# A change to a kernel

A Trainium2 kernel in Tile. Each change is traced through the code before it is run; then its result is given, and at the end why.

## The inputs

From the reference program:

~~~python
D_MODEL = 1024
BATCH = 1
SEQ = 2048
DEPTH = 1
CTX_LEN = 256
GRID_W = 64
N_HEADS = 8
HEAD_DIM = 64
D_ATT = N_HEADS * HEAD_DIM
WIN_ROWS_MAX = 8
WIN_COLS = 16
D_CONV = 512
CONV_WIDTH = 31
N_GROUPS = 4
EXPERTS_PER_GROUP = 8
N_EXPERTS = N_GROUPS * EXPERTS_PER_GROUP
TOP_K_IN_GROUP = 2
D_EXPERT = 512
MOE_BLOCK = 128
NORM_EPS = 1e-6
NEG_INF = -1e30
Q0 = 0
K0 = Q0 + D_ATT
V0 = K0 + D_ATT
GLU0 = V0 + D_ATT
GA0 = GLU0 + 2 * D_CONV
GB0 = GA0 + D_MODEL
D_IN = GB0 + D_MODEL
kernel_name = "hybrid_natten_conformer_hmoe_dit"
_drawn_inputs = setup_inputs
def setup_inputs(seed: int = 0) -> dict:
    key = jax.random.key(seed)
    ks = jax.random.split(key, 25)
    L, D = DEPTH, D_MODEL
    def nrm(k, shape, s):
        return jax.random.normal(k, shape, jnp.float32) * s
    return {
        "x": nrm(ks[0], (BATCH, SEQ, D), 1.0),
        "c": nrm(ks[1], (BATCH, D), 1.0),
        "ctx": nrm(ks[2], (BATCH, CTX_LEN, D), 1.0),
        "c_ctx": nrm(ks[3], (D,), 1.0),
        "w_mod": nrm(ks[4], (L, D, 6 * D), 0.5 * D ** -0.5),
        "b_mod": nrm(ks[5], (L, 6 * D), 0.01),
        "norm_mix": 1.0 + nrm(ks[6], (L, D), 0.02),
        "w_in": nrm(ks[7], (L, D, D_IN), D ** -0.5),
        "rpb": nrm(ks[8], (L, N_HEADS, 2 * WIN_ROWS_MAX - 1, 2 * WIN_COLS - 1), 0.1),
        "w_att_out": nrm(ks[9], (L, D_ATT, D), D_ATT ** -0.5),
        "conv_w": nrm(ks[10], (L, CONV_WIDTH, D_CONV), CONV_WIDTH ** -0.5),
        "conv_b": nrm(ks[11], (L, D_CONV), 0.01),
        "conv_ln_g": 1.0 + nrm(ks[12], (L, D_CONV), 0.02),
        "conv_ln_b": nrm(ks[13], (L, D_CONV), 0.01),
        "w_conv_out": nrm(ks[14], (L, D_CONV, D), D_CONV ** -0.5),
        "w_o": nrm(ks[15], (L, D, D), D ** -0.5),
        "norm_ffn": 1.0 + nrm(ks[16], (L, D), 0.02),
        "w_router_group": nrm(ks[17], (L, D, N_GROUPS), D ** -0.5),
        "b_router_group": nrm(ks[18], (L, N_GROUPS), 0.01),
        "w_router_expert": nrm(ks[19], (L, D, N_EXPERTS), D ** -0.5),
        "b_router_expert": nrm(ks[20], (L, N_EXPERTS), 0.01),
        "w_exp_gate": nrm(ks[21], (L, N_EXPERTS, D, D_EXPERT), D ** -0.5),
        "w_exp_up": nrm(ks[22], (L, N_EXPERTS, D, D_EXPERT), D ** -0.5),
        "w_exp_down": nrm(ks[23], (L, N_EXPERTS, D_EXPERT, D), D_EXPERT ** -0.5),
        "final_norm": 1.0 + nrm(ks[24], (D,), 0.02),
    }
def setup_inputs(seed=0):
    import zlib
    import numpy as np
    out = dict(_drawn_inputs(seed))
    spreads = {}
    factors = {'ctx': 3.399,
     'b_mod': 5.087,
     'norm_mix': 8.0,
     'rpb': 8.0,
     'conv_b': 8.0,
     'conv_ln_g': 8.0,
     'conv_ln_b': 8.0,
     'norm_ffn': 4.938,
     'b_router_group': 8.0,
     'b_router_expert': 8.0,
     'final_norm': 2.852}
    for name, (base, spread) in spreads.items():
        noise = np.random.default_rng([zlib.crc32(name.encode()), seed]).standard_normal(out[name].shape)
        drawn = base * np.exp(spread * noise) if base else spread * noise
        out[name] = __import__('jax').numpy.asarray(drawn.astype(out[name].dtype))
    for name, factor in factors.items():
        out[name] = (out[name] * factor).astype(out[name].dtype)
    return out
~~~

## The kernel

This version passes the check below. Parts that the changes do not touch are left out, as marked.

~~~python
from contextlib import ExitStack
import concourse.bass as bass
import concourse.tile as tile
from concourse import mybir
F32 = mybir.dt.float32
F32R = mybir.dt.float32r
BF16 = mybir.dt.bfloat16
I32 = mybir.dt.int32
AF = mybir.ActivationFunctionType
OP = mybir.AluOpType
AX = mybir.AxisListType
PSUM = bass.MemoryType.PSUM
DRAM = bass.MemoryType.DRAM
S, D, CTX = 2048, 1024, 256
H, HD = 8, 64
NE, DE = 32, 512
NCH, CW = 4, 512
# ... lines 18 to 23 stand in the diff
WR = (0, 4, 12, 20)
# ... lines 25 to 30 stand in the diff
    return ap.bitcast(F32)
class Net:
    def __init__(self, ctx, tc, I, out, scratch):
        self.ctx, self.tc, self.nc = ctx, tc, tc.nc
        self.I, self.out, self.scratch = I, out, scratch
        nc = tc.nc
        self.V, self.A, self.P, self.T, self.SY = nc.vector, nc.scalar, nc.gpsimd, nc.tensor, nc.sync
    def split(self, hi, lo, src):
        self.A.activation(out=hi, in_=src, func=AF.Copy)
        self.V.tensor_tensor(out=lo, in0=src, in1=_f(hi), op=OP.subtract)
    def rstd(self, pool, ss, n, scale):
        V = self.V
        a = pool.tile([128, n], F32, name="rs_a")
        V.tensor_scalar(out=a, in0=ss, scalar1=scale, scalar2=EPS, op0=OP.mult, op1=OP.add)
        r = pool.tile([128, n], F32, name="rs_r")
        self.A.activation(out=r, in_=a, func=AF.Sqrt)
        y = pool.tile([128, n], F32, name="rs_y")
        V.reciprocal(out=y, in_=r)
        V.tensor_tensor(out=r, in0=y, in1=y, op=OP.mult)
        V.tensor_tensor(out=r, in0=r, in1=a, op=OP.mult)
        V.tensor_scalar(out=r, in0=r, scalar1=-0.5, scalar2=1.5, op0=OP.mult, op1=OP.add)
        V.tensor_tensor(out=y, in0=y, in1=r, op=OP.mult)
        return y
    def constants(self):
        ctx, tc, V, P, SY, I = self.ctx, self.tc, self.V, self.P, self.SY, self.I
        cp = self.cp = ctx.enter_context(tc.tile_pool(name="const", bufs=1))
        diff = cp.tile([128, 128], F32, name="diff")
        P.iota(diff, pattern=[[1, 128]], base=0, channel_multiplier=-1, allow_small_or_imprecise_dtypes=True)
        self.ident = cp.tile([128, 128], F32, name="ident")
        V.tensor_scalar(out=self.ident, in0=diff, scalar1=0.0, scalar2=None, op0=OP.is_equal)
        self.tri = cp.tile([128, 128], BF16, name="tri")
        V.tensor_scalar(out=self.tri, in0=diff, scalar1=0.0, scalar2=None, op0=OP.is_gt)
# ... lines 63 to 67 left out
        for n, w in (("norm_mix", 8), ("norm_ffn", 8), ("conv_b", 4), ("conv_ln_g", 4), ("conv_ln_b", 4),
                     ("b_mod", 48)):
            t = cp.tile([128, w], F32, name=n)
            self.nc.scalar.dma_start(out=t, in_=I[n])
            self.small[n] = t
        t = cp.tile([128, 4, TAPS], F32, name="conv_w")
        self.nc.scalar.dma_start(out=t, in_=I["conv_w"])
        self.small["conv_w"] = t
    def mod_first(self, pool, pp, tp, between):
        V, A, P, T, SY, I = self.V, self.A, self.P, self.T, self.SY, self.I
        sl = pool.tile([128, 8, 2], F32, name="sl")
        SY.dma_start(out=sl, in_=I["cc_t"])
        A.activation(out=sl, in_=sl, func=AF.Silu)
        sh = pool.tile([128, 8, 2], F32R, name="sh")
        so = pool.tile([128, 8, 2], F32R, name="so")
        self.split(sh, so, sl)
        m = pool.tile([2, 4, CW], F32, name="m")
        for half in range(2):
            q = [pp.tile([128, CW], F32, name="pj")[0:2] for _ in range(2)]
            for k in range(8):
                w = pool.tile([128, D], F32, name="wmod", bufs=6)
                SY.dma_start(out=w, in_=I["w_mod_n"][k, :, half * D:(half + 1) * D])
                between(8 * half + k)
# ... lines 91 to 98 left out
            A.activation(out=m[:, 2 * half, :], in_=q[0], func=AF.Copy)
            V.tensor_copy(out=m[:, 2 * half + 1, :], in_=q[1])
            t = tp.tile([128, CW], F32, name="tp")[:, 0:16].rearrange("p (j c) -> p j c", c=2)
            for j in range(8):
                T.transpose(t[:, j, :], m[:, 2 * half + j // 4, (j % 4) * 128:(j % 4 + 1) * 128], self.ident[0:2, 0:2])
            V.tensor_copy(out=self.mod[:, 8 * half:8 * half + 8], in_=t[:, :, 0])
            V.tensor_copy(out=self.modc[:, 8 * half:8 * half + 8], in_=t[:, :, 1])
    def stage_a(self, wcp):
        ctx, tc, nc = self.ctx, self.tc, self.nc
        V, A, P, T, SY, I = self.V, self.A, self.P, self.T, self.SY, self.I
        sc = self.scratch
        self.q_s = sc("q_s", [2, 4, 128, S], F32)
# ... lines 111 to 113 left out
        self.ga_s = sc("ga_s", [8, 128, S], F32)
        self.gb_s = sc("gb_s", [8, 128, S], F32)
        self.y_s = sc("y_s", [4, 128, S], F32)
# ... lines 117 to 121 left out
        cxp = s3.enter_context(tc.tile_pool(name="hc", bufs=1, side="right"))
        sx = ExitStack()
        xp = sx.enter_context(tc.tile_pool(name="x", bufs=2, side="right"))
        first = [xp.tile([128, D], F32, name="xt", bufs=XB) for _ in range(4)]
        def between(i):
            for t in (t for t in range(4) if FIRST_X[t] == i):
                SY.dma_start(out=first[t], in_=I["x"][t * 128:(t + 1) * 128, :])
        def load_w(m, stage=None):
            f = (stage or (lambda: wfp.tile([128, D], F32, name="wf")))().rearrange("p (k d) -> p k d", k=8)
            SY.dma_start(out=f, in_=I["w_in"][m])
            h = wp.tile([128, 8, 128], F32R, name="wh")
            l = wp.tile([128, 8, 128], F32R, name="wl")
            A.activation(out=h, in_=f, func=AF.Copy)
            P.tensor_tensor(out=l, in0=f, in1=_f(h), op=OP.subtract)
            return h, l
        def scale_chunk(xs):
            for t in range(0, len(xs), 2):
                ss = xp.tile([128, 2], F32, name="ss", bufs=4)
                for i in range(2):
                    j = jkp.tile([128, D], F32, name="junk")
                    A.activation(out=j, in_=xs[t + i], func=AF.Square, accum_out=ss[:, i:i + 1])
                r = self.rstd(xp, ss, 2, 1.0 / D)
                for i in range(2):
                    V.tensor_scalar(out=xs[t + i], in0=xs[t + i], scalar1=r[:, i:i + 1], scalar2=None, op0=OP.mult)
        wp = st.enter_context(tc.tile_pool(name="w", bufs=2))
        with tc.tile_pool(name="mod", bufs=1) as mp:
            self.mod_first(mp, pjp, tpp, between)
            scale_chunk(first)
            wk = [load_w(m, lambda: mp.tile([128, D], F32, name="wmod", bufs=6)) for m in (4, 5)]
        hp = st.enter_context(tc.tile_pool(name="h", bufs=1))
        hTh, hTl = [], []
        for c in range(NCH):
            hTh.append(hp.tile([128, 8, CW], F32R, name=f"hTh{c}"))
            hTl.append(hp.tile([128, 8, CW], F32R, name=f"hTl{c}"))
        s2 = ExitStack()
        op = s2.enter_context(tc.tile_pool(name="o", bufs=2))
        hTh.append(cxp.tile([128, 8, CTX], F32R, name="hTh4"))
        hTl.append(cxp.tile([128, 8, CTX], F32R, name="hTl4"))
        AB = {}
        def ab(key, m):
# ... lines 162 to 164 left out
            V.tensor_tensor(out=a, in0=m[:, 8:16], in1=bm[:, 8:16], op=OP.add)
            V.scalar_tensor_tensor(out=a, in0=a, scalar=1.0, in1=small["norm_mix"], op0=OP.add, op1=OP.mult)
            V.tensor_tensor(out=b, in0=m[:, 0:8], in1=bm[:, 0:8], op=OP.add)
            AB[key] = a, b
        def load_chunk(c, q=P):
            src, nt = (I["x"], 4) if c < NCH else (I["ctx"], 2)
            base = c * 4 if c < NCH else 0
            xs = [xp.tile([128, D], F32, name="xt", bufs=XB) for _ in range(nt)]
            for t, x in enumerate(xs):
                q.dma_start(out=x, in_=src[(base + t) * 128:(base + t + 1) * 128, :])
            return xs
        def norm_chunk(c, loaded):
            xs, nt = loaded, len(loaded)
            a1, b1 = AB["x" if c < NCH else "c"]
            w = nt * 128
            def step(k):
                p = tpp.tile([128, CW], F32, name="tp")
                for t in range(nt):
                    T.transpose(p[:, t * 128:(t + 1) * 128], xs[t][:, k * 128:(k + 1) * 128], ident)
                f = xp.tile([128, CW], F32, name="hf")
                A.activation(out=f[:, :w], in_=p[:, :w], func=AF.Identity, scale=a1[:, k:k + 1], bias=b1[:, k:k + 1])
                V.tensor_copy(out=hTh[c][:, k, :], in_=f[:, :w])
                (P if k % 2 else V).tensor_tensor(out=hTl[c][:, k, :], in0=f[:, :w], in1=_f(hTh[c][:, k, :]), op=OP.subtract)
# ... lines 188 to 198 left out
        def do_qk(dst, i, w, c, scale, aside=()):
# ... lines 200 to 202 left out
            if scale == 1.0:
                self.split(h[:, :n], l[:, :n], p)
            else:
                A.activation(out=h[:, :n], in_=p, func=AF.Copy, scale=scale)
                V.scalar_tensor_tensor(out=l[:, :n], in0=p, scalar=scale, in1=_f(h[:, :n]), op0=OP.mult, op1=OP.subtract)
# ... lines 208 to 210 left out
                rows = lambda x: _f(x).rearrange("p (r j c) -> p r j c", r=8, j=4)
                A.activation(out=blocks(hb), in_=rows(h), func=AF.Copy)
                P.tensor_copy(out=blocks(lb), in_=rows(l))
                h, l = hb, lb
            f = (lambda t: t) if scale != 1.0 else _f
            SY.dma_start(out=dst[0, i, :, c * CW:c * CW + n], in_=f(h[:, :n]))
            SY.dma_start(out=dst[1, i, :, c * CW:c * CW + n], in_=f(l[:, :n]))
        def do_v(i, w, c):
            p, n = project(w, c)
            nt = n // 128
# ... lines 221 to 223 left out
            for t in range(nt):
                T.transpose(q[:, t * 128:(t + 1) * 128], f[:, t * 128:(t + 1) * 128], ident)
            o = xp.tile([128, 4, 2, 128], F32R, name="vs")
            q4 = q.rearrange("p (t h d) -> p t h d", t=4, h=2)[:, :nt]
            self.split(o[:, :nt, :, 0:64], o[:, :nt, :, 64:128], q4)
            for hh in range(2):
                SY.dma_start(out=self.v_s[2 * i + hh, c * CW:c * CW + n, :].rearrange("(t p) d -> p t d", p=128),
                             in_=_f(o[:, :nt, hh, :]))
# ... lines 232 to 236 left out
        def conv_block(i, u):
            acc = up.tile([128, S], F32, name="cacc")
            cw = small["conv_w"]
            def tap(t):
                if t == 0:
                    V.tensor_scalar(out=acc, in0=u[:, 0:S], scalar1=cw[:, i, 0:1], scalar2=small["conv_b"][:, i:i + 1],
                                    op0=OP.mult, op1=OP.add)
                else:
                    V.scalar_tensor_tensor(out=acc, in0=u[:, t:t + S], scalar=cw[:, i, t:t + 1], in1=acc,
# ... lines 246 to 282 left out
        xp = s3.enter_context(tc.tile_pool(name="v", bufs=2, side="right"))
# ... lines 284 to 338 left out
    def conv_norm(self, p, tp):
        V, A, T, SY = self.V, self.A, self.T, self.SY
        ident, small = self.ident, self.small
        z_s = self.z_s = self.scratch("z_s", [4, 128, S], F32)
        steps = []
# ... lines 344 to 381 left out
    def conv_weights(self, p):
        A, P, SY, I = self.A, self.P, self.SY, self.I
# ... lines 384 to 399 left out
        self.A.activation(out=zh, in_=f, func=AF.Copy)
        self.P.tensor_tensor(out=zl, in0=f, in1=_f(zh), op=OP.subtract)
# ... lines 402 to 404 left out
        self.SY.dma_start(out=f, in_=self.z_s[:, :, c * CT:(c + 1) * CT].rearrange("i p n -> p i n"))
        return f
    def stage_conv(self, between):
        tc = self.tc
        V, A, P, T, SY = self.V, self.A, self.P, self.T, self.SY
# ... lines 410 to 444 left out
    def bias_source(self, p):
        V, SY, I = self.V, self.SY, self.I
# ... lines 447 to 449 left out
        SY.dma_start(out=r, in_=I["rpb"])
        t = p.tile([120, 64], F32, name="rpad")
        V.memset(t, 0.0)
        V.tensor_scalar(out=t[:, 16:47], in0=r, scalar1=-1.0, scalar2=None, op0=OP.mult)
# ... lines 454 to 466 left out
    def attention_start(self, hp, kp):
        V, P, SY = self.V, self.P, self.SY
        pi = kp.tile([128, 1], I32, name="pi")
        P.iota(pi, pattern=[[0, 1]], base=0, channel_multiplier=1)
        ri = kp.tile([128, 1], I32, name="ri")
        V.tensor_scalar(out=ri, in0=pi, scalar1=4, scalar2=None, op0=OP.arith_shift_right)
        rq = kp.tile([128, 1], F32, name="rq")
        V.tensor_copy(out=rq, in_=ri)
        cq = kp.tile([128, 1], F32, name="cq")
        V.tensor_copy(out=cq, in_=pi)
        V.scalar_tensor_tensor(out=cq, in0=rq, scalar=-16.0, in1=cq, op0=OP.mult, op1=OP.add)
        it = kp.tile([128, 32], F32, name="it")
        P.iota(it, pattern=[[1, 32]], base=0, channel_multiplier=0, allow_small_or_imprecise_dtypes=True)
# ... lines 480 to 504 left out
        rows = (12, 16, 12)
# ... lines 506 to 551 left out
    def stage_attention(self, ap):
        tc = self.tc
        V, A, P, T, SY, I = self.V, self.A, self.P, self.T, self.SY, self.I
# ... lines 555 to 558 left out
        with ExitStack() as st:
            wp = st.enter_context(tc.tile_pool(name="aw", bufs=2))
            sp = st.enter_context(tc.tile_pool(name="as", bufs=2, space=PSUM))
# ... lines 562 to 566 left out
            kind = (0, 1, 1, 2)
            def qk(n):
# ... lines 569 to 584 left out
                V.tensor_tensor_reduce(out=sb[:, 0:w], in0=s.rearrange("p a b -> p (a b)")[:, 256:256 + w],
                                       in1=t.rearrange("p a b -> p (a b)"), scale=1.0, scalar=BIG, op0=OP.add, op1=OP.min,
                                       accum_out=mc)
                return w, sb, mc
            def probs(n, x):
                w, sb, mc = x
                p = Ps[n % 3].rearrange("p a b -> p (a b)")
                A.activation(out=p[:, 0:w], in_=sb[:, 0:w], func=AF.Exp, scale=-1.0, bias=mc,
                             accum_out=den[n // 16][:, n % 16:n % 16 + 1])
# ... lines 594 to 628 left out
            def normalise(b, j):
# ... lines 630 to 636 left out
                def scale():
# ... lines 638 to 674 left out
            steps = []
# ... lines 676 to 705 left out
    def mod_rest(self, p, jkp):
        V, A, SY, I = self.V, self.A, self.SY, self.I
        mod, small = self.mod, self.small
        self.rows = self.scratch("rows", [4, D], F32)
        scb = p.tile([128, D], F32, name="scb2", bufs=1)
        SY.dma_start(out=scb, in_=I["cc"][0:1, :].to_broadcast([128, D]))
        A.activation(out=scb, in_=scb, func=AF.Silu)
        def dot(j):
# ... lines 714 to 716 left out
            V.scalar_tensor_tensor(out=scr, in0=w, scalar=1.0, in1=scb, op0=OP.mult, op1=OP.mult,
                                   accum_out=mod[:, j:j + 1])
# ... lines 719 to 728 left out
    def stage_out(self):
        ctx, tc, nc = self.ctx, self.tc, self.nc
        V, A, P, T, SY, I = self.V, self.A, self.P, self.T, self.SY, self.I
        sc, ident, att = self.scratch, self.ident, self.att
        self.acc_s = sc("acc_s", [S + 128, D], F32)
        self.h2_s = sc("h2_s", [S + 128, D], F32)
        self.tab_s = sc("tab_s", [S * NE, 2], F32)
# ... lines 736 to 738 left out
        with ExitStack() as st:
            wp = st.enter_context(tc.tile_pool(name="ow", bufs=1))
            p = st.enter_context(tc.tile_pool(name="ot", bufs=2))
            rp = st.enter_context(tc.tile_pool(name="rt", bufs=2))
# ... lines 743 to 816 left out
            def tokens_out(c, t, x):
                r0 = (c * NT + t) * 128
                SY.dma_start(out=self.acc_s[r0:r0 + 128, :], in_=x)
                ss = rp.tile([128, 1], F32, name="ss")
# ... lines 821 to 842 left out
            def logits(f):
# ... lines 844 to 848 left out
                V.tensor_tensor(out=l, in0=q4[:, :, 36:72], in1=M4(br, 36), op=OP.add)
                V.tensor_tensor(out=l, in0=q4[:, :, 0:36], in1=l, op=OP.add)
                return l
            def first_max(x, n, dn, nm):
                mx = rp.tile([128, NT], F32, name=nm + "m")
                V.tensor_reduce(out=mx, in_=x, op=OP.max, axis=AX.X)
                o = rp.tile([128, NT, n], F32, name=nm + "o")
                V.tensor_tensor(out=o, in0=x, in1=B4(mx, n), op=OP.is_equal)
                V.tensor_tensor(out=o, in0=o, in1=M4(dn, n), op=OP.mult)
                i = rp.tile([128, NT], F32, name=nm + "i")
                V.tensor_reduce(out=i, in_=o, op=OP.max, axis=AX.X)
                V.tensor_tensor(out=o, in0=M4(dn, n), in1=B4(i, n), op=OP.is_equal)
                return o, mx, i
            def route(c, l):
# ... lines 863 to 869 left out
                V.tensor_reduce(out=pg, in_=e4, op=OP.add, axis=AX.X)
                V.reciprocal(out=pg, in_=pg)
                V.tensor_scalar(out=og, in0=og, scalar1=BIG, scalar2=-BIG, op0=OP.mult, op1=OP.add)
                em = rp.tile([128, NT, NE], F32, name="em")
                V.tensor_tensor(out=em.rearrange("p t (g e) -> p t g e", g=4),
                                in0=el.rearrange("p t (g e) -> p t g e", g=4),
                                in1=og[:, :, :, None].to_broadcast([128, NT, 4, 8]), op=OP.add)
                o1, v1, i1 = first_max(em, NE, d32, "a")
                V.scalar_tensor_tensor(out=em, in0=o1, scalar=-3 * BIG, in1=em, op0=OP.mult, op1=OP.add)
                o2, v2, i2 = first_max(em, NE, d32, "b")
# ... lines 880 to 883 left out
                V.tensor_scalar(out=r, in0=ex, scalar1=1.0, scalar2=None, op0=OP.add)
                V.reciprocal(out=r, in_=r)
                src = rp.tile([128, NT, 2, 2], F32, name="src")
                V.tensor_copy(out=src[:, :, :, 0], in_=B4(tok[:, c * NT:(c + 1) * NT], 2))
                V.tensor_tensor(out=src[:, :, 0, 1], in0=r, in1=pg, op=OP.mult)
                V.tensor_tensor(out=src[:, :, 1, 1], in0=src[:, :, 0, 1], in1=ex, op=OP.mult)
                m = rp.tile([128, NT, NE], BF16, name="m")
                V.tensor_tensor(out=m, in0=o1, in1=o2, op=OP.add)
                return m, (o1, i1), (o2, i2), src
            def assign(m, a1, a2, src):
                q = tp.tile([128, CT], F32, name="tp")
                qp, qb = q[:, 0:NE * NT].rearrange("p (t e) -> p t e", t=NT), q[:, 128:128 + NE]
# ... lines 896 to 901 left out
                pb = rp.tile([128, NT, NE], F32, name="pb")
                V.tensor_tensor(out=pb, in0=qp, in1=M4(base, NE), op=OP.add)
                V.tensor_tensor(out=base, in0=qb, in1=base, op=OP.add)
                ad = rp.tile([128, NT, 2], F32, name="ad")
                for k, (o, i) in enumerate((a1, a2)):
                    V.tensor_tensor(out=o, in0=o, in1=pb, op=OP.mult)
                    V.tensor_reduce(out=ad[:, :, k], in_=o, op=OP.add, axis=AX.X)
                    V.tensor_scalar(out=ad[:, :, k], in0=ad[:, :, k], scalar1=float(NE), scalar2=float(NE), op0=OP.mult,
                                    op1=OP.add)
                    V.tensor_tensor(out=ad[:, :, k], in0=ad[:, :, k], in1=i, op=OP.subtract)
                ix = rp.tile([128, NT, 2], I32, name="ix")
                V.tensor_copy(out=ix, in_=ad)
                for t in range(NT):
                    for k in range(2):
                        d = P.indirect_dma_start(
                            out=self.tab_s[:, :], out_offset=bass.IndirectOffsetOnAxis(ap=ix[:, t, k:k + 1], axis=0),
                            in_=src[:, t, k, :], in_offset=None)
                        for o in scat:
                            tc.declare_no_dep(d.ins, o.ins, reason="every assignment has its own slot")
                        scat.append(d)
            mhl = [p.tile([128, 8, CT], F32R, name=n, bufs=1) for n in ("mh", "ml")]
            NC = S // CT
# ... lines 924 to 927 left out
            g1r, a2r, b2r = rows = [wp.tile([128, D], F32, name=f"row{r}") for r in range(3)]
            row = lambda r: SY.dma_start(out=rows[r], in_=self.rows[r:r + 1, :].to_broadcast([128, D]))
# ... lines 930 to 934 left out
            for c in range(NC + 1):
                prev, now = c > 0, c < NC
                lg = lp.tile([128, CT], F32, name="lg") if prev else None
                if now:
# ... lines 939 to 952 left out
                    xs = [tokens_in(c, t) for t in range(NT)]
# ... lines 954 to 971 left out
                if now:
                    out_half(0, 0, mhl, xs[0])
# ... lines 974 to 980 left out
                if now:
                    out_half(0, 1, mhl, xs[0])
                    hn.append(tokens_out(c, 0, xs[0]))
                if prev:
                    todo.append(route(c - 1, logits(f)))
                if now:
                    out_half(1, 0, mhl, xs[1])
                    out_half(1, 1, mhl, xs[1])
                    hn.append(tokens_out(c, 1, xs[1]))
# ... lines 990 to 993 left out
    def stage_moe(self):
        ctx, tc, nc = self.ctx, self.tc, self.nc
        V, A, P, T, SY, I = self.V, self.A, self.P, self.T, self.SY, self.I
        ident = self.ident
        IO = bass.IndirectOffsetOnAxis
        with ExitStack() as st:
            cp = st.enter_context(tc.tile_pool(name="mc", bufs=1))
            wp = st.enter_context(tc.tile_pool(name="mw", bufs=1))
            sp = st.enter_context(tc.tile_pool(name="ms", bufs=1))
# ... lines 1003 to 1006 left out
            cnt = cp.tile([1, NE], I32, name="cnt")
            V.tensor_copy(out=cnt, in_=self.base[0:1, :])
            V.tensor_scalar(out=cnt, in0=cnt, scalar1=63, scalar2=None, op0=OP.add)
            V.tensor_scalar(out=cnt, in0=cnt, scalar1=6, scalar2=None, op0=OP.arith_shift_right)
            g2r = cp.tile([128, D], F32, name="g2r")
            SY.dma_start(out=g2r, in_=self.rows[3:4, :].to_broadcast([128, D]))
            slot = cp.tile([128, NE, 2], F32, name="slot")
            SY.dma_start(out=slot, in_=self.tab_s[0:128 * NE, :].rearrange("(p e) c -> p e c", p=128))
            slo = cp.tile([64, 2, NE, 2], F32, name="slo")
            SY.dma_start(out=slo, in_=self.tab_s[128 * NE:256 * NE, :].rearrange("(b p e) c -> p b e c", b=2, p=64))
            ids = cp.tile([128, NE], I32, name="ids")
            V.tensor_copy(out=ids, in_=slot[:, :, 0])
            ido = cp.tile([64, 2, NE], I32, name="ido")
            V.tensor_copy(out=ido, in_=slo[:, :, :, 0])
            _, nblk = nc.values_load_multi_w_load_instructions(
                cnt, min_val=0, max_val=S // 64,
                skip_runtime_bounds_check_because="an expert has at most one slot per token")
            pah = cp.tile([128, 4, 128], F32R, name="pah")
            pal = cp.tile([128, 4, 128], F32R, name="pal")
            ps = cp.tile([128, DE], F32, name="ps")
            xo = cp.tile([128, 8, 128], F32R, name="xo")
            yo = [cp.tile([64, D], F32, name=f"yo{i}") for i in range(2)]
            WG, WD = {}, {}
            def load(d, e, n):
                src, tag, bufs = (I["w_gu"], "g", GB) if d is WG else (I["w_d"], "d", DB)
                f = sp.tile([128, D], F32, name="ws", bufs=WS)
                SY.dma_start(out=f, in_=src[e, n])
                h = wp.tile([128, D], F32R, name="wh" + tag, bufs=bufs)
                l = wp.tile([128, D], F32R, name="wl" + tag, bufs=bufs)
                A.activation(out=h, in_=f, func=AF.Copy)
# ... lines 1037 to 1044 stand in the diff
                xl = p.tile([128, 8, 128], F32R, name="xl", bufs=1)
                def step(b):
                    t = tp.tile([128, 4, 128], F32, name="t")
                    for k in range(4):
                        T.transpose(t[:, k, :], x[:, (b * 4 + k) * 128:(b * 4 + k + 1) * 128], ident)
                    self.split(xh[:, b * 4:b * 4 + 4, :], xl[:, b * 4:b * 4 + 4, :], t)
                return (xh, xl), [lambda: step(0), lambda: step(1)]
# ... lines 1052 to 1058 stand in the diff
                    t = tp.tile([128, 4, 128], F32, name="t")
                    for k in range(2):
                        T.transpose(t[:, k, :], ps[:, half * 256 + k * 128:half * 256 + (k + 1) * 128], ident)
                    ks = slice(2 * half, 2 * half + 2)
                    self.split(pah[:, ks, :], pal[:, ks, :], t[:, 0:2, :])
                for half in range(2):
                    q = gp.tile([128, 2, 256], F32, name="g")
                    for n in range(4):
                        h, l = WG[e][4 * half + n]
                        for j in range(2):
                            k, c = 2 * n + j, slice(j * CW, (j + 1) * CW)
                            T.matmul(q, xh[:, k, :], h[:, c], start=(k == 0), stop=False)
                            T.matmul(q, xh[:, k, :], l[:, c], start=False, stop=False)
                            T.matmul(q, xl[:, k, :], h[:, c], start=False, stop=(k == 7))
# ... lines 1073 to 1081 stand in the diff
                qs = [yp.tile([128, CW], F32, name=f"y{half}") for half in range(2)]
                for k in range(4):
                    h, l = WD[e][k]
                    for half, q in enumerate(qs):
                        c = slice(half * CW, (half + 1) * CW)
                        T.matmul(q, pah[:, k, :], h[:, c], start=(k == 0), stop=False)
                        T.matmul(q, pah[:, k, :], l[:, c], start=False, stop=False)
                        T.matmul(q, pal[:, k, :], h[:, c], start=False, stop=(k == 3))
                    if k == 0:
                        turn(1)
                    at(8 + k)
# ... lines 1093 to 1105 stand in the diff
                        lo()
                    T.matmul(q, s, h, start=first, stop=last)
                    if not last:
                        lo()
                def turn(ks):
                    t = tp.tile([128, 8, 64], F32, name="t")
                    for i, k in enumerate(ks):
                        T.transpose(t[:, i, :], ps[0:64, k * 128:(k + 1) * 128], ident[0:64, 0:64])
                    kk = slice(ks[0], ks[-1] + 1)
                    self.split(pah[:, kk, 0:64], pah[:, kk, 64:128], t[:, 0:len(ks), :])
                for half, a, b in ((0, 0, 256), (1, 0, 128), (1, 128, 256)):
                    w2 = b - a
                    q = gp.tile([128, 2, 256], F32, name="g")[:, :, 0:w2]
                    for n in range(4):
                        h, l = WG[e][4 * half + n]
# ... lines 1121 to 1124 left out
                        if a and n == 2:
                            turn((0, 1))
                    s = p.tile([64, 2, 256], F32, name="s", bufs=2)[:, :, 0:w2]
                    A.activation(out=s, in_=q[64:128], func=AF.Copy)
                    V.tensor_tensor(out=s, in0=q[0:64], in1=s, op=OP.add)
# ... lines 1130 to 1136 stand in the diff
                    for half in halves:
                        c = slice(half * CW, (half + 1) * CW)
                        pair(qs[half], pah[:, k, :], h[:, c], l[:, c], k == 0, k == 3)
                down(0)
                turn((2,))
                down(1)
                down(2, (0,))
                turn((3,))
                down(2, (1,))
                down(3)
                for half, q in enumerate(qs):
                    c = slice(half * CW, (half + 1) * CW)
# ... lines 1149 to 1155 stand in the diff
            ahead = [(WG, n) for n in range(ga)] + [(WD, n) for n in range(da)]
            ld = lambda e, d, n: (lambda: load(d, e, n))
            new = lambda e: gather(p.tile([128, D], F32, name="xg", bufs=2), ids[:, e:e + 1])
            xg = {e: new(e) for e in range(2)}
            for d, n in ahead:
                load(d, 0, n)
            x, steps = rows_t(xg.pop(0))
            steps[0]()
            steps[1]()
            for e in range(NE):
                more = e + 1 < NE
                gather(yo[0], ido[:, 0, e:e + 1])
                if e + 2 < NE:
                    xg[e + 2] = new(e + 2)
                late = [ld(e, d, n) for d, n in order if (d, n) not in ahead]
                mid = {n: [] for n in range(12)}
                late[0]()
                late[1]()
                for n, f in zip((0, 1, 2, 3, 4, 5, 6, 8), late[2:]):
                    mid[n].append(f)
                if more:
                    for n, (d, m) in enumerate(ahead):
# ... lines 1178 to 1183 stand in the diff
                    gather(yo[1], ido[:, 1, e:e + 1])
                    block64(e, ido[:, 0, e:e + 1], slo[:, 0, e, 1:2])
                    with tc.If(nblk[e] > 3):
                        rows_t64(yo[1])
                        block64(e, ido[:, 1, e:e + 1], slo[:, 1, e, 1:2])
                        with tc.If(nblk[e] > 4):
                            with tc.For_i(4, nblk[e], 1) as b:
                                sl = p.tile([64, 2], F32, name="sl", bufs=1)
                                SY.dma_start(out=sl, in_=self.tab_s.rearrange("(p e) c -> p e c", e=NE)[bass.ds(b * 64, 64), e, :])
                                si = p.tile([64, 1], I32, name="si", bufs=1)
                                V.tensor_copy(out=si, in_=sl[:, 0:1])
# ... lines 1195 to 1215 stand in the diff
    a = {k: np.asarray(v) for k, v in i.items()}
    o = {}
    col = lambda v, n: np.ascontiguousarray(v.reshape(n, 128).T)
    o["x"] = a["x"].reshape(S, D)
    o["ctx"] = a["ctx"].reshape(CTX, D)
    o["cc"] = np.stack([a["c"].reshape(D), a["c_ctx"].reshape(D)])
    o["cc_t"] = np.ascontiguousarray(o["cc"].reshape(2, 8, 128).transpose(2, 1, 0))
    o["w_mod_n"] = np.ascontiguousarray(a["w_mod"][0][:, :2 * D]).reshape(8, 128, 2 * D)
    o["w_mod_t"] = np.ascontiguousarray(a["w_mod"][0].T).reshape(48, 128, D)
# ... lines 1225 to 1227 left out
    o["w_in"] = np.ascontiguousarray(a["w_in"][0].reshape(8, 128, 36, 128).transpose(2, 1, 0, 3))
    o["rpb"] = a["rpb"][0].reshape(120, 31)
    kp = lambda w, k: np.ascontiguousarray(w.reshape(k, 128, -1).transpose(1, 0, 2))
# ... lines 1231 to 1233 left out
    o["conv_w"] = np.ascontiguousarray(a["conv_w"][0].reshape(TAPS, 4, 128).transpose(2, 1, 0))
    for n in ("conv_b", "conv_ln_g", "conv_ln_b"):
        o[n] = col(a[n][0], 4)
    o["w_r"] = kp(np.concatenate([a["w_router_group"][0], a["w_router_expert"][0]], axis=1), 8)
    o["b_r"] = np.concatenate([a["b_router_group"][0], a["b_router_expert"][0]])[None]
    gu = np.stack([a["w_exp_gate"][0], a["w_exp_up"][0]], axis=2).reshape(NE, 4, 2, 128, 2, 2, 256)
    o["w_gu"] = np.ascontiguousarray(gu.transpose(0, 5, 1, 3, 2, 4, 6)).reshape(NE, 8, 128, D)
    o["w_d"] = a["w_exp_down"][0].reshape(NE, 4, 128, D)
    o["final_norm"] = a["final_norm"].reshape(1, D)
    return o
def build(tc, I, out, scratch=None, stop=None):
    with ExitStack() as ctx:
        if scratch is None:
            dp = ctx.enter_context(tc.tile_pool(name="dram", bufs=1, space=DRAM))
            scratch = lambda n, s, d: dp.tile(s, d, name=n)
        net = Net(ctx, tc, I, out, scratch)
        net.constants()
        sc, sh = ExitStack(), ExitStack()
        net.stage_a(lambda: sc.enter_context(tc.tile_pool(name="cw", bufs=1, side="right")))
        if stop == "a":
            return
        hp = sh.enter_context(tc.tile_pool(name="ah", bufs=2))
        net.attention_start(hp, sh.enter_context(tc.tile_pool(name="ak", bufs=1)))
        net.stage_conv(net.first_head)
# ... lines 1258 to 1260 left out
        with tc.tile_pool(name="att", bufs=1, side="right") as ap:
            net.stage_attention(ap)
            sh.close()
            if stop == "att":
                d = scratch("att_s", [128, 4, S], F32)
                tc.nc.sync.dma_start(out=d, in_=net.att)
                return
            net.stage_out()
        if stop == "out":
            d = scratch("base_s", [128, NE], F32)
# ... lines 1271 to 1277 stand in the diff
    from concourse.bass_utils import run_bass_kernel_spmd
    laid = _layout(np, inputs)
    nc = bacc.Bacc("TRN2", target_bir_lowering=False, num_devices=1)
    arrays, I = {}, {}
    for n in _INS:
# ... lines 1283 to 1290 stand in the diff
~~~

## The check

Each version is built for the chip and then run in the instruction-level simulator with its race detector on. The run must end, and the outputs must be finite and agree with the reference within bounds. A version can fail by a data race, a semaphore race, a deadlock, NaN or inf, wrong values, a read of memory that it has not written, or a refusal by the build. The simulator fills memory that was never written with NaN and refuses most reads of bytes that still belong to an earlier tile. Tile gives a tile its slot at its first write; tiles of one tag take their slots in the order in which the code first writes them, while other ready work may be reordered; a deadlock over slots is found when the kernel is built.

## Change 1, to the kernel above

~~~diff
--- before.py
+++ after.py
@@ -18,6 +18,8 @@
 CT, NT = 256, 2
 GB, DB, WS = 10, 4, 9
 XB = 8
+BESIDE = 6
+FIN_AT = {5: 2, 7: 2, 9: 2}
 FIRST_X = (6, 8, 10, 12)
 POOL_LO = (("g", 1), ("d", 2))
 SK = S + CTX
@@ -25,6 +27,7 @@
 WC = (0, 8, 24, 32)
 SKL = 23 * 64 + 8 * 64
 TAPS = 31
+PAD = 128
 EPS = 1e-6
 BIG = 1e30
 def _f(ap):
@@ -1037,8 +1040,8 @@
                 eng = P if (tag, n) in POOL_LO else V
                 eng.tensor_tensor(out=l, in0=f, in1=_f(h), op=OP.subtract)
                 d.setdefault(e, []).append((h, l))
-            def gather(x, idx):
-                P.indirect_dma_start(out=x, out_offset=None, in_=self.h2_s[:, :], in_offset=IO(ap=idx, axis=0))
+            def gather(x, idx, src=self.h2_s):
+                P.indirect_dma_start(out=x, out_offset=None, in_=src[:, :], in_offset=IO(ap=idx, axis=0))
                 return x
             def rows_t(x):
                 xh = p.tile([128, 8, 128], F32R, name="xh", bufs=1)
@@ -1052,7 +1055,19 @@
             def add_rows(y, n, idx):
                 P.indirect_dma_start(out=self.acc_s[:, :], out_offset=IO(ap=idx, axis=0), in_=y[:n], in_offset=None,
                                      compute_op=OP.add)
-            def block(e, x, mid, between):
+            def normed(n, y, z):
+                V.tensor_tensor(out=y, in0=y, in1=z, op=OP.add)
+                final(n, [y])
+            def final(n, ys):
+                ss = p.tile([128, len(ys)], F32, name="fs", bufs=2)
+                for i, y in enumerate(ys):
+                    A.activation(out=_f(wl_free)[:n], in_=y, func=AF.Square, accum_out=ss[:n, i:i + 1])
+                r = self.rstd(p, ss, len(ys), 1.0 / D)
+                for i, y in enumerate(ys):
+                    V.scalar_tensor_tensor(out=y, in0=y, scalar=r[:n, i:i + 1], in1=fn[:n], op0=OP.mult, op1=OP.mult)
+            def put_rows(y, n, idx):
+                P.indirect_dma_start(out=self.out[:, :], out_offset=IO(ap=idx, axis=0), in_=y, in_offset=None)
+            def block(e, x, mid, between, z=None):
                 xh, xl = x
                 at = lambda n: [f() for f in mid.get(n, ())]
                 def turn(half):
@@ -1073,9 +1088,9 @@
                         at(4 * half + n)
                         if half and n == 2:
                             turn(0)
-                    z = ps[:, half * 256:half * 256 + 256]
-                    A.activation(out=z, in_=q[:, 0, :], func=AF.Silu)
-                    V.scalar_tensor_tensor(out=z, in0=z, scalar=slot[:, e, 1:2], in1=q[:, 1, :], op0=OP.mult, op1=OP.mult)
+                    a = ps[:, half * 256:half * 256 + 256]
+                    A.activation(out=a, in_=q[:, 0, :], func=AF.Silu)
+                    V.scalar_tensor_tensor(out=a, in0=a, scalar=slot[:, e, 1:2], in1=q[:, 1, :], op0=OP.mult, op1=OP.mult)
                 between[0]()
                 between[1]()
                 y = p.tile([128, D], F32, name="y", bufs=1)
@@ -1093,13 +1108,17 @@
                 V.tensor_tensor(out=y[:, 0:CW], in0=qs[0], in1=g2r[:, 0:CW], op=OP.mult)
                 A.activation(out=y[:, CW:D], in_=qs[1], func=AF.Copy)
                 P.tensor_tensor(out=y[:, CW:D], in0=y[:, CW:D], in1=g2r[:, CW:D], op=OP.mult)
-                add_rows(y, 128, ids[:, e:e + 1])
+                if z is None:
+                    add_rows(y, 128, ids[:, e:e + 1])
+                else:
+                    normed(128, y, z)
+                    return y
             def rows_t64(x):
                 t = tp.tile([128, 8, 64], F32, name="t")
                 for k in range(8):
                     T.transpose(t[:, k, :], x[:, k * 128:(k + 1) * 128], ident[0:64, 0:64])
                 self.split(xo[:, :, 0:64], xo[:, :, 64:128], t)
-            def block64(e, idx, w):
+            def block64(e, idx, w, z=None):
                 def pair(q, s, h, l, first, last):
                     lo = lambda: T.matmul(q[0:64], s[:, 0:64], l, start=False, stop=False)
                     if last:
@@ -1130,7 +1149,7 @@
                     A.activation(out=s[:, 0, :], in_=s[:, 0, :], func=AF.Silu)
                     V.scalar_tensor_tensor(out=ps[0:64, half * 256 + a:half * 256 + b], in0=s[:, 0, :], scalar=w,
                                            in1=s[:, 1, :], op0=OP.mult, op1=OP.mult)
-                y = p.tile([128, D], F32, name="y", bufs=1)
+                y = p.tile([128, D], F32, name="y", bufs=1) if z is None else sp.tile([128, D], F32, name="ws", bufs=WS)
                 qs = [yp.tile([128, CW], F32, name=f"y{half}") for half in range(2)]
                 def down(k, halves=(0, 1)):
                     h, l = WD[e][k]
@@ -1149,7 +1168,12 @@
                     A.activation(out=y[0:64, c], in_=q[64:128], func=AF.Copy)
                     V.tensor_tensor(out=y[0:64, c], in0=q[0:64], in1=y[0:64, c], op=OP.add)
                 P.tensor_tensor(out=y[0:64], in0=y[0:64], in1=g2r[0:64], op=OP.mult)
-                add_rows(y, 64, idx)
+                if z is None:
+                    add_rows(y, 64, idx)
+                else:
+                    gather(z, idx, self.acc_s)
+                    V.tensor_tensor(out=z, in0=y[0:64], in1=z, op=OP.add)
+                    final(64, [z])
             st.enter_context(tc.manual_schedule())
             ga, da = GB - 8, DB - 4
             order = [(WG, n) for n in range(8)] + [(WD, n) for n in range(4)]
@@ -1178,6 +1202,8 @@
                         mid[8].append(ld(e + 1, d, m))
                 mid[10].append(lambda: rows_t64(yo[0]))
                 nx, steps = rows_t(xg.pop(e + 1)) if more else (None, [lambda: None] * 2)
+                if not more:
+                    break
                 block(e, x, mid, steps)
                 x = nx
                 with tc.If(nblk[e] > 2):
@@ -1195,21 +1221,47 @@
                                 gather(yo[1], si[:, 0:1])
                                 rows_t64(yo[1])
                                 block64(e, si[:, 0:1], sl[:, 1:2])
-    def stage_end(self):
-        tc, nc = self.tc, self.nc
-        V, A, SY, I = self.V, self.A, self.SY, self.I
-        with tc.tile_pool(name="fin", bufs=4) as p:
-            fn = p.tile([128, D], F32, name="fn", bufs=1)
+            e = NE - 1
+            fn = p.tile([128, D], F32, name="xg", bufs=2)
             SY.dma_start(out=fn, in_=I["final_norm"].to_broadcast([128, D]))
-            for t in range(S // 128):
-                x = p.tile([128, D], F32, name="fx", bufs=6)
-                (SY if t % 2 else nc.scalar).dma_start(out=x, in_=self.acc_s[t * 128:(t + 1) * 128, :])
-                j = p.tile([128, D], F32, name="fj")
-                ss = p.tile([128, 1], F32, name="fs")
-                A.activation(out=j, in_=x, func=AF.Square, accum_out=ss)
-                r = self.rstd(p, ss, 1, 1.0 / D)
-                V.scalar_tensor_tensor(out=j, in0=x, scalar=r, in1=fn, op0=OP.mult, op1=OP.mult)
-                SY.dma_start(out=self.out[t * 128:(t + 1) * 128, :], in_=j)
+            z = gather(p.tile([128, D], F32, name="xg", bufs=2), ids[:, e:e + 1], self.acc_s)
+            wl_free = wp.tile([128, D], F32R, name="wlg", bufs=GB)
+            xs, nt = [], S // 128
+            def read():
+                t = len(xs)
+                xs.append(sp.tile([128, D], F32, name="ws", bufs=WS))
+                SY.dma_start(out=xs[t], in_=self.acc_s[t * 128:(t + 1) * 128, :])
+            done = []
+            def write():
+                t = len(done)
+                if t % 2 == 0:
+                    final(128, xs[t:t + 2])
+                (P if t < BESIDE else SY).dma_start(out=self.out[t * 128:(t + 1) * 128, :], in_=xs[t])
+                done.append(t)
+            for n in range(12):
+                mid[n].append(read)
+            for n, k in FIN_AT.items():
+                mid[n] += [write] * k
+            y = block(e, x, mid, steps, z)
+            with tc.If(nblk[e] > 2):
+                block64(e, ido[:, 0, e:e + 1], slo[:, 0, e, 1:2], yo[0])
+            while len(done) < nt:
+                if len(xs) < nt:
+                    read()
+                write()
+            put_rows(y, 128, ids[:, e:e + 1])
+            with tc.If(nblk[e] > 2):
+                put_rows(yo[0], 64, ido[:, 0, e:e + 1])
+                with tc.If(nblk[e] > 3):
+                    with tc.For_i(3, nblk[e], 1) as b:
+                        sl = p.tile([64, 2], F32, name="sl", bufs=1)
+                        SY.dma_start(out=sl, in_=self.tab_s.rearrange("(p e) c -> p e c", e=NE)[bass.ds(b * 64, 64), e, :])
+                        si = p.tile([64, 1], I32, name="si", bufs=1)
+                        V.tensor_copy(out=si, in_=sl[:, 0:1])
+                        gather(yo[1], si[:, 0:1])
+                        rows_t64(yo[1])
+                        block64(e, si[:, 0:1], sl[:, 1:2], yo[1])
+                        put_rows(yo[1], 64, si[:, 0:1])
 _INS = ["x", "ctx", "cc", "cc_t", "w_mod_n", "w_mod_t", "b_mod", "norm_mix", "w_in", "rpb", "w_att", "conv_w", "conv_b", "conv_ln_g",
         "conv_ln_b", "w_conv", "w_o", "norm_ffn", "w_r", "b_r", "w_gu", "w_d", "final_norm"]
 def _layout(np, i):
@@ -1271,7 +1323,6 @@
             tc.nc.sync.dma_start(out=d, in_=net.base)
             return
         net.stage_moe()
-        net.stage_end()
 def kernel(**inputs):
     import numpy as np
     import concourse.bacc as bacc
@@ -1283,8 +1334,8 @@
         v = np.ascontiguousarray(laid[n])
         arrays[f"in_{n}_dram"] = v
         I[n] = nc.dram_tensor(f"in_{n}_dram", v.shape, mybir.dt.from_np(v.dtype), kind="ExternalInput").ap()
-    out = nc.dram_tensor("out_0_dram", (S, D), F32, kind="ExternalOutput").ap()
+    out = nc.dram_tensor("out_0_dram", (S + PAD, D), F32, kind="ExternalOutput").ap()
     with tile.TileContext(nc) as tc:
         build(tc, I, out)
     r = run_bass_kernel_spmd(nc, [arrays], core_ids=[0])
-    return r.results[0]["out_0_dram"].reshape(1, S, D)
+    return r.results[0]["out_0_dram"][:S].reshape(1, S, D)
~~~

### Trace

1. The hunks in order.
- Constants `BESIDE = 6`, `FIN_AT`, `PAD = 128`.
- `gather` takes a source, so `acc_s` can be gathered.
- New `normed`, `final`, `put_rows`: tag `fs` [128, len(ys)] with bufs 2, the `rstd` tags in pool `p`, junk output `_f(wl_free)`, scatter into `self.out`.
- `block`: local `z` renamed `a`; with `z` given it returns a normalised `y`.
- `block64`: with `z` given, `y` comes from tag `ws`, then gather, add, `final(64, [z])`.
- The expert loop breaks at e = 31 before `block`.
- `stage_end` is removed; the tail runs expert 31 with tags `xg`, `wlg`, `ws`, 16 reads of `acc_s`, 16 writes of `out`.
- `out_0_dram` grows to 2176 rows; the host keeps rows 0 to 2047.

2. State at the break. For e = 31 `more` is false, `steps` is two empty lambdas, `x` holds the rows of expert 31. `late` has 12 - 2 = 10 loads (`ga = 2`, `da = 0`): two run at once, eight sit in `mid[0..6]` and `mid[8]`. `mid[10]` holds `rows_t64(yo[0])`. All are defined before `break`.

3. Tag `xg`, bufs 2. The last gathered tiles are xg[30] and xg[31]. The steps that read xg[31] run as `between` in block 30. `fn` and `z` therefore take slots whose readers are already traced, and both slots are free to hand over.

4. Tag `wlg`, bufs 10. `wl_free` gets its slot at the first `Square`, in `mid[5]`, after the load of WG n = 7 in the same list. Expert 31 holds eight `wlg` tiles, expert 30's are finished, and `wl_free` is the ninth of ten. It fits.

5. Is the junk operand legal? The line is `A.activation(out=_f(wl_free)[:n], ...)`: an F32 view of an F32R tile in SBUF, written by ScalarE. No printed line reads `wl_free`, so no matmul consumes it. The Trainium skill does not say whether the build restricts an F32 write into a float32r tile; this remains a possible refusal, not a shown one.

6. Tag `ws`, `WS = 9`: can the reads run out of slots? `at(n)` is called for n = 0..7 and 8..11. Within a list the order is weight load, `read`, writes.
- at 0..4: a staging load, then a read; xs0..xs4 are held (5). The staging tile is freed after its split.
- at 5: load WD0 (6), read xs5, writes t = 0, 1; xs2..xs5 remain (4).
- at 6: load, read xs6 (5). at 7: read xs7 (6), writes 2, 3 (4 remain).
- at 8: load WD3, read xs8 (5). at 9: read xs9 (6), writes 4, 5 (4 remain).
- at 10, 11: xs10, xs11; six are held, xs6..xs11.
- The `If` takes a seventh for `y` of `block64`.
- While loop: read xs12, write 6; read xs13, write 7; up to read xs15, write 9; then writes 10..15. The peak stays at seven.

Counting by free slots there is no shortage. If slots went strictly round in turn, the tile nine allocations back must be free. Order: L L, then L r0, L r1, L r2, L r3, L r4, L r5 (allocations 1 to 14). r0 is allocation 4, so allocation 13, the load in `mid[5]`, would need r0's slot, which is freed only by write 0, traced after it. Tile allocates from a free pool, so allocation 13 takes a finished staging slot and no cycle forms. How `tc.manual_schedule()` treats this is not printed.

7. Do the paired norms find their tiles? Write t = 0 uses `xs[0:2]` with six read; t = 6 uses `xs[6:8]`; t = 14 uses `xs[14:16]` with all sixteen read. `ss` is [128, 2], both columns are written on 128 partitions, and `rstd` reads exactly those. `normed(128, y, z)` has `ss` [128, 1], fully written as well.

8. The case n = 64. `block64` with `z` calls `final(64, [z])`. There `ss = p.tile([128, len(ys)], F32, name="fs", bufs=2)` is [128, 1]. The only write is `accum_out=ss[:n, i:i + 1]`, partitions 0..63. Next comes `r = self.rstd(p, ss, len(ys), 1.0 / D)`, whose first instruction is `V.tensor_scalar(out=a, in0=ss, ...)` with `a` of shape [128, n]. It reads all 128 partitions. Who writes partitions 64..127 under this tile? No line does. The slot belonged to an earlier `fs` tile: three come from `mid[5]`, `mid[7]`, `mid[9]` and one from `normed`, so both slots have been used. The read touches bytes of an earlier tile, which the simulator refuses. Only `r[:n]` is used later, but the refusal comes at the read.

9. Does that code run? It sits under `with tc.If(nblk[e] > 2)` for e = 31. `cnt` is (count + 63) >> 6, so the branch needs at least 129 assignments to expert 31. The mean is 2048 × 2 / 32 = 128. The router biases have spread 0.08 after scaling; `norm_ffn` is scaled by 4.938, so logits have a spread near 5, and the shared shift `b2r` skews the load per expert. The count of expert 31 cannot be formed from the printed lines. With the threshold at the mean and a skewed distribution, the branch is taken with a chance somewhat under one half.

10. Values when the branch is not taken. `acc_s` receives no add from expert 31. The plain writes give norm(acc) for all rows; `put_rows(y, 128, ids[:, e:e + 1])` then overwrites the rows of expert 31 with norm(acc + y). A token's other expert has a lower index, so its add is already in `acc_s` when `z` is gathered. That arithmetic agrees with the removed `stage_end`.

11. Ordering on DRAM. The reads and the gather of `acc_s` follow `add_rows` of expert 30; `acc_s` is a DRAM pool tile with tracked accesses. `self.out` is written by GpSimd for t < 6, by SP for the rest, then by the scatter. The Trainium skill, DMA: Bandwidth & Descriptors, warns that a shared queue does not order two DMAs, so the order rests on Tile's write-after-write wait on `self.out[:, :]`, which overlaps every plain write. Of `acc_s`, the removed stage carried only its own reads.

12. Padding slots. Unused entries of `ids` come from the fill of `tab_s`, which is left out. `acc_s` has S + 128 rows and `out` now has S + 128, so an index valid for one is valid for the other. Whether rows 2048 onward of `acc_s` are initialised is in lines left out; `add_rows` reads them as an accumulate destination, and the new gather into `z` reads them outright. Pad rows of `out` that stay unwritten are cut by `[:S]`.

13. Weighing. Slots, pairing and values close. The one fault shown by printed lines is step 8: `rstd` reads partitions 64..127 of a half-written `ss`. It is certain on every schedule once expert 31 holds 129 tokens or more, and absent otherwise. A build refusal over `wl_free` or over `ws` slots would come earlier but is not shown. A pass needs the branch untaken and steps 5, 6, 11 and 12 all to hold. The outcome is close to even, and the likeliest failure is the stale read.

Verdict before the run: it reads memory that it has not written, or goes out of bounds (chance of passing: 42 in 100).

### Result

The version read memory that it had not written, or went out of bounds.

~~~text
RuntimeError: Attempt to read data for sbuf tensor fs_34091 (id: 3588) accessed memory that's potentially conflicting with
  - fs_33922 (line 1062, 
~~~

## Trying a fix

Step 8 found this fault. The message, cut after `line 1062`, names `fs_34091` as the tile read and `fs_33922` as the earlier one. Line 1062 is the `ss` allocation in `final`, whose upper 64 partitions `rstd` reads unwritten. The norm must cover only the written `n` partitions.

~~~diff
--- before.py
+++ after.py
@@ -42,11 +42,11 @@
         self.A.activation(out=hi, in_=src, func=AF.Copy)
         self.V.tensor_tensor(out=lo, in0=src, in1=_f(hi), op=OP.subtract)
-    def rstd(self, pool, ss, n, scale):
+    def rstd(self, pool, ss, n, scale, rows=128):
         V = self.V
-        a = pool.tile([128, n], F32, name="rs_a")
+        a = pool.tile([128, n], F32, name="rs_a")[0:rows]
         V.tensor_scalar(out=a, in0=ss, scalar1=scale, scalar2=EPS, op0=OP.mult, op1=OP.add)
-        r = pool.tile([128, n], F32, name="rs_r")
+        r = pool.tile([128, n], F32, name="rs_r")[0:rows]
         self.A.activation(out=r, in_=a, func=AF.Sqrt)
-        y = pool.tile([128, n], F32, name="rs_y")
+        y = pool.tile([128, n], F32, name="rs_y")[0:rows]
         V.reciprocal(out=y, in_=r)
         V.tensor_tensor(out=r, in0=y, in1=y, op=OP.mult)
@@ -1063,5 +1063,5 @@
                 for i, y in enumerate(ys):
                     A.activation(out=_f(wl_free)[:n], in_=y, func=AF.Square, accum_out=ss[:n, i:i + 1])
-                r = self.rstd(p, ss, len(ys), 1.0 / D)
+                r = self.rstd(p, ss[:n], len(ys), 1.0 / D, n)
                 for i, y in enumerate(ys):
                     V.scalar_tensor_tensor(out=y, in0=y, scalar=r[:n, i:i + 1], in1=fn[:n], op0=OP.mult, op1=OP.mult)
~~~

With `rows` at 64, every `rstd` operand stops at partition 63, where `accum_out` and the following instructions have written; the 128-row callers keep their extent. No tile grows. The remaining risk lies past the old stop: the scatter of `yo[0]`, the `For_i` for more than three blocks, and padding rows of `acc_s`, whose initialisation stands in left-out lines. The first gather of those rows probably ran already, so a pass is more likely than not. Chance of passing: 77 in 100.

The patched version passed the check.

The pass confirms that cutting the `rstd` operands to the written `n` partitions removes the refused read and that nothing reached behind it fails in the simulator on these inputs; whether the body of the last `For_i` ran is not shown, and the patched version was not run on a chip. It does not separate the slices of the three tiles from `ss[:n]`. The patch cures the fault and gives up no part of the change.

## Why change 1 failed

In the simulator most reads of a pooled tile may cover only the bytes written under that tile, since the slot's other bytes may still belong to an earlier one. The rule is the check's own. In the kernel before the change `stage_end` wrote `accum_out=ss` on all 128 partitions.

By the code only the checker objects: `rstd` is elementwise per partition and only `r[:n, i:i + 1]` is consumed, so the stale partitions reach no output (not run on a chip).

The trace in hindsight. Step 8 decided it, and it holds. Steps 4 and 6 misplace two loads: by `zip((0, 1, 2, 3, 4, 5, 6, 8), late[2:])` the load of WG n = 7 is in `mid[3]`, not `mid[5]`, and the load in `mid[5]` is WD1, not WD0. The slot counts are unaffected.

Step 9 was a guess: "somewhat under one half"; the refusal indicates that a 64-row branch ran, so that guess leaned the wrong way. The patched version keeps `_f(wl_free)[:n]`, the `ws` rotation, the writes to `self.out` and the gather from `acc_s` unchanged, which settles steps 5, 6, 11 and 12 for the build and the simulator, not for the chip. Step 6 rested on unprinted behaviour of `tc.manual_schedule()`, step 11 on Tile's tracking of `self.out`, step 12 on left-out fills.

To carry over. When a change calls a helper written for 128 partitions from a path that fills only `[:n]` of a pooled tile, compare the partitions written with those the helper's first instruction reads, including in branches that depend on the data.
